# A change to a kernel

A Trainium2 kernel in raw Bass. Each change is traced through the code before it is run; then its result is given, and at the end why.

## The inputs

From the reference program:

~~~python
D_MODEL = 1024
BATCH = 1
SEQ = 512
DEPTH = 2
F_WIDTH = D_MODEL
F_GROUP_DIM = 128
F_GROUPS = F_WIDTH // F_GROUP_DIM
RET_HEADS = 4
RET_DK = D_MODEL // RET_HEADS
RET_DV = D_MODEL // RET_HEADS
RET_QK = RET_HEADS * RET_DK
RET_V = RET_HEADS * RET_DV
CHUNK = 128
ROPE_BASE = 10000.0
DECAY_OFFSET_FWD = 0.0
DECAY_OFFSET_BWD = 0.5
D_FF = 2816
CONV_WIDTH = 3
N_MOD = 6
EPS = 1e-6
IN_SIZES = (F_WIDTH, RET_QK, RET_QK, RET_V, RET_V, D_MODEL, D_MODEL)
D_IN = F_WIDTH + 2 * RET_QK + 2 * RET_V + 2 * D_MODEL
DEPTH_2 = 1
CTX_LEN = 256
GRID_W = 64
N_MOD_2 = 9
M_HEADS = 4
M_HD = 128
M_W = M_HEADS * M_HD
CONV_W = 3
POOL_WINDOWS = (2, 4, 8, 16)
POOL_GROUPS = len(POOL_WINDOWS)
POOL_W = 512
POOL_GW = POOL_W // POOL_GROUPS
MIX_W = M_W + POOL_W
M_COLS = 3 * M_W + 4 * M_HEADS
IN_COLS = M_COLS + POOL_W
_drawn_inputs = setup_inputs
def setup_inputs(seed=0):
    out = dict(first_inputs(seed))
    for name, value in second_inputs(seed + 1).items():
        if name != "x":
            out[name + "_2"] = value
    return out
def setup_inputs(seed=0):
    import zlib
    import numpy as np
    out = dict(_drawn_inputs(seed))
    spreads = {}
    factors = {'norm1_g': 6.387,
     'norm2_g': 5.009,
     'conv_b': 5.343,
     'conv_b_2': 3.691,
     'i_bias_2': 8.0,
     'head_norm_2': 4.978}
    for name, (base, spread) in spreads.items():
        noise = np.random.default_rng([zlib.crc32(name.encode()), seed]).standard_normal(out[name].shape)
        drawn = base * np.exp(spread * noise) if base else spread * noise
        out[name] = __import__('jax').numpy.asarray(drawn.astype(out[name].dtype))
    for name, factor in factors.items():
        out[name] = (out[name] * factor).astype(out[name].dtype)
    return out
~~~

## The kernel

This version passes the check below. Parts that the changes do not touch are left out, as marked.

~~~python
from contextlib import ExitStack
import numpy as np
import concourse.bass as bass
from concourse import mybir
F32 = mybir.dt.float32
F32R = mybir.dt.float32r
ALU = mybir.AluOpType
ACT = mybir.ActivationFunctionType
S = 512
C = 256
D = 1024
DT = 8
# ... lines 13 to 20 left out
PCOLS = {}
# ... lines 22 to 25 left out
    PCOLS[_name] = _at
    _at += _n
NP = _at
MODS = [("ada", 0, v, t) for t in range(8) for v in (1, 0)] + \
# ... lines 30 to 39 left out
    def __init__(self, name, sem, plan, step=1):
        self.name, self.sem, self.step, self.n = name, sem, step, 0
# ... lines 42 to 44 left out
    def up(self, *names):
        self.n += self.step
        for name in names:
            self.value[name] = self.n
        return self.step
    def at(self, name):
        return 1 if self.dry else self.value[name]
class Lane:
# ... lines 53 to 55 left out
    def wait_ge(self, signal, *name):
        value = signal.at(name)
        if self.passed.get(signal.name, 0) < value:
            self.passed[signal.name] = value
            self.e.wait_ge(signal.sem, value)
class Ring:
# ... lines 62 to 66 left out
    def wait(self, lane, i):
        if self.freed[i] is not None:
            signal, was = self.freed[i]
            lane.wait_ge(signal, *was)
    def hand(self, i, signal, *freed):
        self.freed[i] = (signal, freed)
    def take(self, lane, name, signal, *freed):
        i = self.n % self.size
        self.n += 1
        self.wait(lane, i)
        before = self.freed[i]
        self.freed[i] = (signal, freed)
        self.place[name] = i, before and (before[0].name, before[1])
        return i
# ... lines 81 to 85 left out
    def of(self, *name):
        return self.place[name][0] if name in self.place else 0
    def before(self, *name):
        return self.place[name][1] if name in self.place else None
class Walk:
    def __init__(self, load=None, work=None):
        self.load, self.work = load, work
        self.n, self.d, self.done = 16, 0, {("ada", 0, 0), ("ada", 0, 1)}
# ... lines 94 to 98 left out
        which, l, v, t = MODS[m]
# ... lines 100 to 126 left out
    def beside(self):
        self.ticks += 1
        some, of = self.pace
# ... lines 130 to 137 left out
def program(nc, ws, wm, xT, cT, params, cond, consts, sel_d, out, plan):
# ... lines 139 to 141 left out
    with ctx:
        def signal(name, step=1):
            signals[name] = Signal(name, ctx.enter_context(nc.semaphore(f"s_{name}")), plan, step)
            return signals[name]
        def sb(name, shape, dt=F32, stack=None):
            return (stack or ctx).enter_context(nc.sbuf_tensor(name, shape, dt))
        mm = signal("mm")
        whi, hi, ev, sq = (signal(n) for n in ("whi", "hi", "ev", "sq"))
        wlo, lo, dv, ssq, modv = (signal(n) for n in ("wlo", "lo", "dv", "ssq", "modv"))
# ... lines 151 to 157 stand in the diff
        WH = sb("WH", [128, NW, 1024], F32R)
        WL = sb("WL", [128, NW, 1024], F32R)
        HH = sb("HH", [128, DT, S], F32R)
        HL = sb("HL", [128, DT, S], F32R)
# ... lines 162 to 165 left out
        X = sb("X", [128, DT, S])
        Z = sb("Z", [128, DT, S])
        SCR = sb("SCR", [128, 7, S])
        SSQ = sb("SSQ", [128, S])
        PAR = sb("PAR", [128, NP])
# ... lines 171 to 173 left out
        V4 = sb("V4", [128, 8])
        HM = sb("HM", [128, 4])
        OC = sb("OC", [128, 3])
        IDN = sb("IDN", [128, 128])
# ... lines 178 to 180 left out
        RC = sb("RC", [128, 8])
# ... lines 182 to 187 left out
        CB = sb("CB", [128, 2, 1024], stack=st1)
# ... lines 189 to 196 left out
        ZC = sb("ZC", [128, DT, C], stack=st2)
# ... lines 198 to 202 left out
        PS = [ctx.enter_context(nc.psum_tensor(f"ps{i}", [128, S], F32)) for i in range(8)]
        STAT, DEN = PS[6], PS[7]
        banks = Ring("banks", 6, plan)
# ... lines 206 to 209 left out
        def SA(*name):
            return SCR[:, sa.of(*name), :]
        def SD(*name):
            return SCR[:, 4 + sd.of(*name), :]
        def SW(*name):
            return SCR[:, sw.of(*name), :]
# ... lines 216 to 222 stand in the diff
            return GH[:, i, 0:n], GL[:, i, 0:n]
        def hx(k, n=S):
            return HH[:, k, 0:n], HL[:, k, 0:n]
# ... lines 226 to 232 left out
        def xx(t):
            return X[:, t, :]
# ... lines 235 to 315 left out
        def tensor(e):
# ... lines 317 to 342 left out
            def done(inst, *names):
                inst.then_inc(mm.sem, mm.up(*names))
                for name in names:
                    upto[name] = cur["n"]
            def take_bank(name, freed_by, *freed):
                return PS[banks.take(pe, name, freed_by, *freed)]
            def lin(name, nk, spec, mov, o, ready=None, bg=True, lows=lo):
                for k in range(nk):
                    if ready:
                        pe.wait_ge(lows, *ready(k))
# ... lines 353 to 407 left out
            def warm(n):
                pe.wait_ge(dv, "ones")
                i = banks.n % 6
                banks.wait(pe, i)
                for _ in range(n):
                    e.matmul(PS[i][:, :], ONR[:, 0:1].to_broadcast([128, 128]), ONR[:, 0:1].to_broadcast([128, S]), start=True, stop=True)
            def rms_first(k, n, oc, last):
                if k not in IN_TURN:
                    pe.wait_ge(*added_by(k, last))
                    stat_free()
                    for t in range(n // 128):
                        inst = e.matmul(STAT[:, t:t + 1], SSQ[:, t * 128:t * 128 + 128], OC[:, oc:oc + 1], start=True, stop=True)
                    done(inst, ("ss", k))
                    return
                pe.wait_ge(*(added_by(k, last - 1) if last > 1 else (sq, "sq", k, 0)))
                stat_free()
                for t in range(n // 128):
                    e.matmul(STAT[:, t:t + 1], SSQ[:, t * 128:t * 128 + 128], OC[:, oc:oc + 1],
                             start=t == 0, stop=False, skip_group_check=True)
                pe.wait_ge(sq, "sq", k, last)
                for t in range(n // 128):
# ... lines 429 to 434 stand in the diff
                pe.wait_ge(power, k)
                pe.wait_ge(idn_in, "idn")
                for t in range(n // 128):
                    inst = spread(V4[:, 4 + t:5 + t], t)
                done(inst, ("bc", k))
                stat["free"] = (freed_by, freed)
            def token_mix(l):
# ... lines 442 to 449 stand in the diff
                def channel_dft(g, *held):
                    p = take_bank(("cd", l, g), lo, "cd", l, g)
                    pe.wait_ge(dv, "zero", l)
# ... lines 453 to 455 left out
                    for t in range(4):
                        cc = slice(0, 66) if t < 2 else slice(128, 194)
                        mm3(p[:, t * 66:t * 66 + 66], uh[:, t * 128:t * 128 + 128], ul[:, t * 128:t * 128 + 128],
                            CH[:, cc], CL[:, cc], t == 0, False, skip_group_check=True)
                    inst = mm3(p[0:2, 132:198], uh[:, 512:514], ul[:, 512:514], CH[:, 0:66], CL[:, 0:66], False, True,
                               skip_group_check=True)
                    done(inst, ("cd", l, g), *held)
                def gate(what, base, n):
# ... lines 464 to 470 stand in the diff
                    if g < 8:
                        p = take_bank(("u", l, g), ev, "u", l, g)
                        lin(("u", l, g), 8, lambda k: ("w_in", l, k * 128, g * 128), hx, p[:, :])
                    else:
                        gate("gf", 40, g - 8)
# ... lines 476 to 486 left out
                for q in range(4):
                    p = take_bank(("f", l, q), lo, "f", l, q)
# ... lines 489 to 595 left out
            def conv_ffn(l):
# ... lines 597 to 607 left out
                def up(c):
                    p = take_bank(("up", l, c), dv, "up", l, c)
                    lin(("up", l, c), 8, lambda k: ("ffn_up", l, k * 128, c * 128), hx, p[:, :])
                for half in range(2):
                    for jj in range(11):
                        j0 = half * 11 + jj
                        if j0 == 0:
                            pair = [take_bank(("up", l, c), dv, "up", l, c) for c in (0, 22)]
# ... lines 616 to 662 left out
            def out_alone(j, more):
                k = ("ao", j, 0)
                walk.need("mod", 0, 3 * j + 2)
                pe.wait_ge(idn_in, "idn")
# ... lines 667 to 673 left out
                def tile_sum(t):
                    a = ("an",) + more
                    pe.wait_ge(*((ssq, "pair", a, t) if t < 6 else (sq, "sq", a, t)))
# ... lines 677 to 802 left out
            def columns_of_gates():
                stat_free()
                pe.wait_ge(dv, "scans")
                pe.wait_ge(idn_in, "idn")
# ... lines 807 to 811 left out
            def running_max(h, d):
                if h == 0:
                    stat_free()
                elif h == 1:
                    banks.wait(pe, 2 + d)
# ... lines 817 to 838 left out
            def score_bank(*name):
                n = SCORES[name]
                if n < 2:
                    banks.wait(pe, 4 + n % 2)
# ... lines 843 to 864 left out
            def sums(h, c):
                if c == 0:
                    if h == 0:
                        for d in range(2):
                            banks.wait(pe, d)
                        pe.wait_ge(modv, "m", len(MODS) - 1)
# ... lines 871 to 874 left out
                for d in range(2):
# ... lines 876 to 882 left out
                    inst = e.matmul(DEN[0:2, a:b], ROW[:, d, :], el, start=False, stop=c == 5 and d == 1,
                                    skip_group_check=True)
# ... lines 885 to 892 left out
            def head_sums(h):
                pe.wait_ge(sq, "hn", h)
# ... lines 895 to 938 left out
            def early(*units):
# ... lines 940 to 1016 left out
        def scalar(e):
            act = Lane(e)
            at = {"w": 0}
            def weights(name=None, ahead=AHEAD):
                want = -1 if name is None else upto.get(name, -1)
                while at["w"] <= min(want + ahead, len(chunks) - 1):
                    i = at["w"]
                    src, wh, _ = low_stage(i)
                    if split_done(i)[0] is wlo and chunks[i][0][0] == "poolm":
                        at["w"] += 1
                        continue
                    if i >= NW:
                        act.wait_ge(mm, "w", i - NW)
                    of = folded_weights(i)
                    if of:
                        act.wait_ge(pw, "wsum", *of)
                        e.activation(wh[:, 0:512], SD("wsum", *of), ACT.Copy)
                        e.activation(wh[:, 512:1024], src[:, 512:1024], ACT.Copy).then_inc(whi.sem, whi.up(("w", i)))
                    else:
                        act.wait_ge(landed[i % NS], "w", i)
                        if chunks[i][0][0] == "w_middle" and chunks[i][0][1]:
                            act.wait_ge(mm, "yr", 0, 7)
                        elif chunks[i][0][0] == "w_q" and chunks[i][0][1] == 0:
                            act.wait_ge(mm, "og", 3)
                        e.activation(wh, src, ACT.Copy).then_inc(whi.sem, whi.up(("w", i)))
                    at["w"] += 1
            def mod_load(m):
                b, w = mod_buffer(m)
                act.wait_ge(*mod_freed(mod_before(m)))
                e.dma_start(w, wm[m]).then_inc(modl[b].sem, modl[b].up(("m", m)))
            def mod_work(m, d):
                which, l, v, d = MODS[m]
                if which == "cond":
# ... lines 1050 to 1052 left out
                    e.activation(CB[:, d, :], w, ACT.Silu).then_inc(ev.sem, ev.up(("cond", d)))
            walk = Walk(load=mod_load, work=mod_work)
            def high(dst, src, *name, **more):
                e.activation(dst, src, ACT.Identity if "bias" in more else ACT.Copy, **more).then_inc(hi.sem, hi.up(name))
            def take(name, freed_by, *freed):
                return SCR[:, sa.take(act, name, freed_by, *freed), :]
            def square(k, t, src, n, first=False):
                if first:
                    if k in FIRST_SQUARE:
# ... lines 1062 to 1068 stand in the diff
                    affine_one(k, t, n, dst, bias)
            def affine_one(k, t, n, dst, bias):
                act.wait_ge(dv, "aff", k, t)
                high(dst(t)[0], SD("aff", k, t)[:, 0:n], "h", k, t, bias=bias(t))
            def token_mix(l):
# ... lines 1074 to 1078 left out
                k = ("n1", l)
                if l:
                    act.wait_ge(mm, "up", l - 1, 43)
                for t in range(DT):
                    affine_one(k, t, S, hx, lambda t: MOD[:, l, t:t + 1])
                    weights((k, t), ahead=0 if l and 3 < t < 6 else 1)
                if l == 0:
                    mod_load(16)
# ... lines 1087 to 1093 left out
                early = EARLY[l]
                weights(("u", l, early - 1))
                walk.tick()
                def copy_u(g):
                    U = take(("U", l, g), dv, "fold", l, g)
                    act.wait_ge(mm, "u", l, g)
                    e.activation(U, bank("u", l, g)[:, :], ACT.Copy).then_inc(ev.sem, ev.up(("u", l, g)))
# ... lines 1101 to 1116 left out
                def gate_out(what, n):
                    T = Z[:, n, :] if what == "gf" else take((what, l, n), lo, "mg", l, n)
                    if what == "gf":
# ... lines 1120 to 1122 left out
                for g in range(min(early, 4)):
                    copy_u(g)
                for g in range(2):
                    fold_high(g)
                    if early > 4:
                        copy_u(4 + g)
                for j in range(8):
                    g = early + j
# ... lines 1131 to 1138 stand in the diff
                        fold_high(j + 2)
                for q in range(4):
                    weights(("f", l, q), ahead=1)
                    act.wait_ge(mm, "f", l, q)
# ... lines 1143 to 1145 left out
                for n in range(8):
                    if n >= early:
                        gate("gf", n)
                    weights(("yf", l, n))
                    T = take(("yb", l, n), dv, "ysum", l, n)
# ... lines 1151 to 1161 left out
                def part_b(h, first=None, second=None):
# ... lines 1163 to 1180 left out
                    for t in range(2):
# ... lines 1182 to 1185 left out
                        e.activation(T, bank("g", l, h, t)[:, :], ACT.Silu).then_inc(ev.sem, ev.up(("g", l, h, t)))
                def part_c(h):
# ... lines 1188 to 1191 left out
                    if (l, h) != (1, 3):
                        a = 1408 + (h + 1) % 4 * 896
                        e.dma_start(MASK, consts[:, a:a + 896]).then_inc(mask_in.sem, mask_in.up(("mask", (4 * l + h + 1) // 4, (h + 1) % 4)))
# ... lines 1195 to 1233 left out
            def conv_ffn(l):
# ... lines 1235 to 1242 left out
                for half in range(2):
                    for jj in range(11):
# ... lines 1245 to 1248 left out
                        for c in (j0, 22 + j0):
# ... lines 1250 to 1254 left out
                            e.activation(T, bank("up", l, c)[:, :], ACT.Identity, scale=par("cw", (l * 3 + 1) * 44 + c),
                                         bias=par("cb", l * 44 + c)).then_inc(ev.sem, ev.up(("up", l, c)))
# ... lines 1257 to 1304 left out
            def out_alone(j, more):
                k = ("ao", j, 0)
                walk.need("mod", 0, 3 * j + 2)
                def bring(t):
                    act.wait_ge(mm, "xs", k, t)
                    e.activation(X[:, t, :], bank("xs", k, t)[:, :], ACT.Copy).then_inc(ev.sem, ev.up(("out+", k, t)))
# ... lines 1311 to 1331 left out
            def swiglu(who, f, half, n, zt):
# ... lines 1333 to 1336 left out
                for jj in range(11):
                    pair = jj == 0 and half == 0
# ... lines 1339 to 1342 left out
                    T = take(("sa", who, half, jj), low_by(who), "shid", who, half, jj)[:, 0:n]
                    act.wait_ge(mm, "sa", who, half, jj)
                    e.activation(T, bank("sa", who, half, jj)[:, 0:n], ACT.Silu).then_inc(ev.sem, ev.up(("sa", who, half, jj)))
                    if not pair:
# ... lines 1347 to 1351 left out
                for nn in range(8):
# ... lines 1353 to 1355 left out
                    if half == 0:
                        if who == "c" and nn == 0:
                            act.wait_ge(modv, "m", len(MODS) - 1)
                        e.activation(zt(nn), bank("sd", who, 0, nn)[:, 0:n], ACT.Copy).then_inc(ev.sem, ev.up(("sd", who, 0, nn)))
# ... lines 1360 to 1373 stand in the diff
            conv_ffn(1)
            walk.need("mod", 0, 8)
            walk.behind.append(closing_norm())
            walk.pace = (3, 4)
            swiglu("c", 0, 0, C, zc)
# ... lines 1379 to 1386 left out
            swiglu("c", 0, 1, C, zc)
            def context_norms():
                yield from ada_out(0, 1, C, xc, (1, 1))
                act.wait_ge(mm, "sb", "c", 1, 10)
                yield from ada_norm(1, 1, C, hc)
# ... lines 1392 to 1419 left out
            for h in range(NH):
                weights(("uc", h))
                parts = (("ux", S, h * 768 + 256), ("uc", C, h * 768))
                for part, (name, n, a) in enumerate(parts):
                    T = take((name, h), lo, "u", h, part)[:, 0:n]
                    act.wait_ge(mm, "uc", h)
                    e.activation(T, bank(name, h)[:, 0:n], ACT.Identity, scale=par("cw2", 4 + h),
                                 bias=par("cb2", h)).then_inc(ev.sem, ev.up((name, h)))
                if h == NH - 1:
                    weights(("v2c", 1))
                for part, (name, n, a) in enumerate(parts):
                    T = SA(name, h)[:, 0:n]
                    act.wait_ge(dv, name, h)
                    e.activation(T, T, ACT.Silu).then_inc(ev.sem, ev.up(("silu", h, part)))
                    act.wait_ge(ev, "silu", h, part)
# ... lines 1435 to 1464 left out
            def exponents(h, c):
                for d in range(2):
# ... lines 1467 to 1474 left out
                    before = sw.before("e", h, c, d)
                    if before:
                        act.wait_ge(signals[before[0]], *before[1])
# ... lines 1478 to 1485 left out
            def weigh(h, c):
                for d in range(2):
# ... lines 1488 to 1490 left out
                    if n >= 4:
                        act.wait_ge(mm, "sum", *WEIGHED_OF[n - 4])
                    high(GH[:, 14 + n % 4, 0:b - a], SW("e", h, c, d)[:, 0:b - a], "e", h, c, d)
            def denominators(h):
                act.wait_ge(mm, "sum", h, 5, 1)
# ... lines 1496 to 1500 left out
            def normalize(h, d):
                act.wait_ge(mm, "nb", h, d)
                T = SCR[:, 5 + sn.take(act, ("dn", h, d), *((lo, "mix", h) if d == 0 else (dv, "hh", h))), :]
                e.activation(T, STAT[:, :], ACT.Copy).then_inc(ev.sem, ev.up(("nb", h, d)))
                if d:
                    act.wait_ge(dv, "hh", h)
                    act.wait_ge(mm, "ss", ("hn", h - 1) if h else ("an", 1, 1))
                    e.activation(SSQ[:, :], SN("dn", h, 0), ACT.Square).then_inc(sq.sem, sq.up(("hn", h)))
# ... lines 1509 to 1568 left out
            for nn in range(8):
# ... lines 1570 to 1574 left out
                e.activation(Z[:, nn, :], PS[WOB[nn]][:, :], ACT.Copy).then_inc(ev.sem, ev.up(("wo", nn)))
# ... lines 1576 to 1584 left out
        def vector(e):
            dve = Lane(e)
            at = {"w": 0}
            def weights(name=None, ahead=AHEAD):
                want = -1 if name is None else upto.get(name, -1)
                while at["w"] <= min(want + ahead, len(chunks) - 1):
                    i = at["w"]
                    src, wh, wl = low_stage(i)
                    of = folded_weights(i)
                    if chunks[i][0][0] == "poolm":
                        if split_done(i)[0] is wlo:
                            dve.wait_ge(landed[i % NS], "w", i)
                            dve.wait_ge(mm, "w", i - NW)
                            e.tensor_copy(wh, src).then_inc(wlo.sem, wlo.up(("w", i)))
                    elif of:
                        T = take(("wsum", *of), wlo, "w", i)
                        dve.wait_ge(whi, "w", i)
                        e.tensor_tensor(wl[:, 0:512], T, wh[:, 0:512].bitcast(F32), ALU.subtract)
                        e.tensor_tensor(wl[:, 512:1024], src[:, 512:1024], wh[:, 512:1024].bitcast(F32), ALU.subtract).then_inc(
                            wlo.sem, wlo.up(("w", i)))
                    elif chunks[i][0][0] == "w_middle":
                        part = slice(64, 128)
                        dve.wait_ge(whi, "w", i)
                        e.tensor_tensor(wl[part, :], src[part, :], wh[part, :].bitcast(F32), ALU.subtract).then_inc(
                            wlo.sem, wlo.up(("w", i)))
                    else:
                        dve.wait_ge(whi, "w", i)
                        e.tensor_tensor(wl, src, wh.bitcast(F32), ALU.subtract).then_inc(wlo.sem, wlo.up(("w", i)))
                    at["w"] += 1
            def mod_work(m, d):
# ... lines 1615 to 1618 left out
                if which == "ada":
                    dve.wait_ge(ev, "silu")
                    bias, res = par("adab", l * 48 + v * 8 + t), MOD[:, l, v * 8 + t:v * 8 + t + 1]
                else:
                    dve.wait_ge(ev, "cond", d)
# ... lines 1624 to 1632 left out
                for i, (a, b, products) in enumerate(parts):
                    if i:
                        dve.wait_ge(modv, "m", m, d, 0)
                    e.tensor_tensor_reduce(out=products, in0=a, in1=b, scale=1.0, scalar=res if i else bias, op0=ALU.mult,
                                           op1=ALU.add, accum_out=res).then_inc(
# ... lines 1638 to 1641 left out
            def take(name, freed_by, *freed):
                return SCR[:, 4 + sd.take(dve, name, freed_by, *freed), :]
# ... lines 1644 to 1650 left out
            def add_square(k, t, n):
                dve.wait_ge(sq, "sq", k, t)
                if t > 1:
                    s, name = added_by(k, t - 1)[0], added_by(k, t - 1)[1:]
                    dve.wait_ge(s, *name)
                e.tensor_tensor(SSQ[:, 0:n], SSQ[:, 0:n], SA("sq", k, t)[:, 0:n], ALU.add).then_inc(
                    ssq.sem, ssq.up(("sum", k, t)))
            def pair_of_squares(k, t, n):
                A = SA("sq", k, t) if t else SSQ
                dve.wait_ge(sq, "sq", k, t + 1)
                e.tensor_tensor(A[:, 0:n], A[:, 0:n], SA("sq", k, t + 1)[:, 0:n], ALU.add).then_inc(
                    ssq.sem, ssq.up(("pair", k, t)))
# ... lines 1663 to 1670 stand in the diff
                if k not in IN_TURN and added_by(k, 7)[0] is ssq:
                    add_square(k, 7, n)
            def affine(k, n, src, dst, a_col, b_col, *more):
                for _ in affine_steps(k, n, src, dst, a_col, b_col):
                    pass
            def affine_steps(k, n, src, dst, a_col, b_col, at_once=False):
                def low_part(t):
                    low_of(dst(t)[1], SD("aff", k, t)[:, 0:n], dst(t)[0], b_col(t), ALU.add, "h", k, t)
                for t in range(DT):
                    T = take(("aff", k, t), lo, "h", k, t)[:, 0:n]
                    dve.wait_ge(mm, "bc", k)
                    made(e.scalar_tensor_tensor(out=T, in0=src(t), scalar=a_col(t), in1=STAT[:, 0:n], op0=ALU.mult,
# ... lines 1683 to 1685 left out
                    if t == DT - 1 and not at_once:
# ... lines 1687 to 1691 left out
            def scale_of(k, mod, gain):
                made(e.scalar_tensor_tensor(out=AB[:, :], in0=mod, scalar=1.0, in1=gain, op0=ALU.add, op1=ALU.mult), "ab", k)
            def token_mix(l):
# ... lines 1695 to 1697 left out
                k = ("n1", l)
                if l:
                    dve.wait_ge(modv, "ada", l, 1)
                    scale_of(k, MOD[:, l, 8:16], par("n1", l * 8, 8))
                    rms_first(k, S)
                    dve.wait_ge(dv, "ab", k)
                    steps = affine_steps(k, S, xx, hx, lambda t: AB[:, t:t + 1], lambda t: MOD[:, l, t:t + 1])
                    for t in range(DT):
# ... lines 1706 to 1713 stand in the diff
                    for m in range(1, 4):
                        mod_work(m, 0)
                    steps = affine_steps(k, S, xx, hx, lambda t: AB[:, t:t + 1], lambda t: MOD[:, l, t:t + 1], True)
                    for t in range(DT):
                        dve.wait_ge(modv, "m", 2 * t)
                        made(e.scalar_tensor_tensor(out=AB[:, t:t + 1], in0=MOD[:, 0, 8 + t:9 + t], scalar=1.0,
                                                    in1=par("n1", t), op0=ALU.add, op1=ALU.mult), "ab", k, t)
# ... lines 1721 to 1723 left out
                        if 1 < t + 1 < DT:
                            mod_work(2 * t + 2, 0)
                        elif t == 0:
                            weights((k, 0), ahead=0)
                        next(steps)
# ... lines 1729 to 1734 stand in the diff
                    dve.wait_ge(mm, "dn", l - 1, 1, 7)
                for T in (GHf, GLf):
                    for a in (16 * S, 0):
# ... lines 1738 to 1745 left out
                early = EARLY[l]
                weights(("u", l, early - 1))
                walk.tick()
                def fold(g):
                    U = SA("U", l, g)
                    W = take(("fold", l, g), lo, "uf", l, g)
                    dve.wait_ge(ev, "u", l, g)
                    e.tensor_tensor(W[:, 1:256], U[:, 1:256], U[:, 511:256:-1], ALU.add)
# ... lines 1754 to 1787 left out
                for n in range(8):
# ... lines 1789 to 1791 left out
                    A, B = bank("ya", l, n), SA("yb", l, n)
# ... lines 1793 to 1797 left out
                    dve.wait_ge(ev, "gf", l, n)
                    dve.wait_ge(dv, "ysum", l, n)
                    made(e.tensor_tensor(Z[:, n, :], T, Z[:, n, :], ALU.mult), "yf", l, n)
                def part_a(h):
                    for w in range(2):
# ... lines 1803 to 1807 left out
                        B = take(("ropeB", l, h, w, 0), dv, "rot", l, h, w, 0)
                        As = [take(("ropeA", l, h, w, half), lo, "qk", l, h, w, half) for half in range(2)]
                        for half, A in enumerate(As):
                            if half:
                                B = take(("ropeB", l, h, w, 1), dv, "rot", l, h, w, 1)
# ... lines 1813 to 1845 left out
                def part_d(h):
                    for t in range(2):
                        T = SA("g", l, h, t)
                        dve.wait_ge(sq, "sq", ("r", l, h), t)
# ... lines 1850 to 1898 left out
            def conv_ffn(l):
# ... lines 1900 to 1911 left out
                for half in range(2):
                    for jj in range(11):
# ... lines 1914 to 1928 left out
                        A, B = SA("up", l, j0), SA("up", l, 22 + j0)
# ... lines 1930 to 2030 left out
            def swiglu(who, f, half, n, zt):
# ... lines 2032 to 2039 left out
                for jj in range(11):
                    pair = jj == 0 and half == 0
# ... lines 2042 to 2046 left out
                    T = SA("sa", who, half, jj)[:, 0:n]
# ... lines 2048 to 2055 left out
                for nn in range(8):
                    step("sd", who, half, nn)
                    if half:
# ... lines 2059 to 2061 left out
                        made(e.tensor_tensor(z, bank("sd", who, 1, nn)[:, 0:n], z, ALU.add), "sd", who, 1, nn)
                        if 0 < nn - late < 7:
                            add_square(("ao", {"c": 0, "x": 0, "y": 2}[who], 1 if who == "c" else 0), nn - late, n)
            e.memset(OC[:, 0:1], 1.0 / 1024).then_inc(dv.sem, dv.up(("oc0",)))
# ... lines 2066 to 2071 stand in the diff
            made(e.memset(ONR[:, :].bitcast(F32), 1.0), "ones")
            token_mix(0)
            conv_ffn(0)
            token_mix(1)
# ... lines 2076 to 2079 left out
            swiglu("c", 0, 0, C, zc)
# ... lines 2081 to 2087 left out
            swiglu("c", 0, 1, C, zc)
            def context_norms():
                yield from ada_out(0, 1, 0.5, C, zc, xc, (1, 1))
# ... lines 2091 to 2220 left out
            def normalize(h, d):
                T = SN("dn", h, d)
                dve.wait_ge(ev, "nb", h, d)
                dve.wait_ge(mm, "sum", h, 5, 1)
                made(e.tensor_tensor(T, PS[2 * (h % 2) + d][:, :], T, ALU.mult), "nrm", h, d)
                if d:
                    A = SN("dn", h, 0)
# ... lines 2228 to 2235 left out
            def head_norm(h):
                A = SN("dn", h, 0)
                dve.wait_ge(mm, "bc", ("hn", h))
                dve.wait_ge(sq, "hn", h)
# ... lines 2240 to 2316 left out
        def gpsimd(e):
            pool = Lane(e)
            def root(k, n):
# ... lines 2320 to 2322 left out
                if NORMS.index(k):
                    pool.wait_ge(mm, "bc", NORMS[NORMS.index(k) - 1])
                e.tensor_tensor(V4[:, 4:4 + nt], V4[:, 0:nt], HM[:, 0:nt], ALU.pow).then_inc(power.sem, power.up((k,)))
            def add_square(k, t):
                pool.wait_ge(sq, "sq", k, t)
                if t > 1:
                    s, name = added_by(k, t - 1)[0], added_by(k, t - 1)[1:]
                    pool.wait_ge(s, *name)
                e.tensor_tensor(SSQ[:, :], SSQ[:, :], SA("sq", k, t), ALU.add).then_inc(pssq.sem, pssq.up(("sum", k, t)))
            def out_one(j, col, n, xt, t):
# ... lines 2333 to 2335 left out
                e.tensor_tensor(xt(t), xt(t), T, ALU.add).then_inc(padd.sem, padd.up(("out+", k, t)))
            def out(j, col, n, xt):
                root(("ao", j, col), n)
                for t in range(0, DT, 2):
# ... lines 2340 to 2346 left out
            def weight_sums(l, n):
                i = upto["yf", l, n]
                w = stage[:, i % NS, :]
                before = sd.before("wsum", l, n)
                if before:
                    pool.wait_ge(signals[before[0]], *before[1])
# ... lines 2353 to 2358 stand in the diff
                    weight_sums(l, n)
                scores_low(l, 0)
                for h in range(NH):
# ... lines 2362 to 2366 left out
            def context_norm():
                root(("an", 0, 1), C)
            def closing_norm():
# ... lines 2370 to 2373 left out
                for t in range(DT):
                    if t % 2:
                        add_square(("an", 0, 0), t)
# ... lines 2377 to 2436 left out
        def sync(e):
            sp = Lane(e)
            nch = len(chunks)
            def mod_load(m):
                b, w = mod_buffer(m)
                if m >= 6:
                    sp.wait_ge(modv, "m", mod_before(m))
                e.dma_start(w, wm[m]).then_inc(modl[b].sem, modl[b].up(("m", m)))
            def load(i):
# ... lines 2446 to 2470 stand in the diff
                        e.dma_start(xc(t), cT[t]).then_inc(c_in.sem, c_in.up(("c",)))
                if i == select_at:
                    sp.wait_ge(lo, "h", ("an", 1, 1), 7)
                    e.dma_start(SEL, sel_d).then_inc(sel_in.sem, sel_in.up(("sel",)))
                    e.dma_start(TAB[:, 1024:1280], consts[:, 4992:5248]).then_inc(sel_in.sem, sel_in.up(("sel",)))
                    for g in range(4):
                        e.dma_start(reciprocal(g), consts[:, 5248 + 512 * g:5760 + 512 * g]).then_inc(sel_in.sem, sel_in.up(("sel",)))
                load(i)
            for t in range(DT):
                s = out_added(("ao", 2, 0), t)
# ... lines 2481 to 2487 stand in the diff
                 ("n1", 1), *[("r", 1, h) for h in range(NH)], ("n2", 1),
                 ("an", 0, 1), ("fin",), ("an", 0, 0), ("ao", 0, 0), ("an", 1, 0), ("ao", 0, 1), ("an", 1, 1),
                 *[("hn", h) for h in range(NH)], ("ao", 1, 0), ("an", 2, 0), ("ao", 2, 0)]
        IN_TURN = {("n1", 0), ("n1", 1), ("n2", 0), ("n2", 1), ("ao", 1, 0), ("an", 2, 0), ("ao", 2, 0),
                   ("r", 0, NH - 1), ("r", 1, NH - 1)}
        FIRST_SQUARE = {k: before for before, k in zip(NORMS, NORMS[1:])}
        SLOTS_FREE = {("c", 0): ("dn", 1, 1, 7), ("x", 0): ("sd", "c", 0, 7), ("x", 1): ("sd", "x", 0, 7),
                      ("c", 1): ("sd", "x", 1, 7), ("y", 0): ("sum", 3, 5, 1), ("y", 1): ("sd", "y", 0, 7)}
# ... lines 2496 to 2498 left out
        def added_by(k, t):
            if k in TILE_SUMS:
                return (ssq, "pair", k, t - 1) if t % 2 and t < 7 else (mm, "sum", k, t)
            return (pssq if k == ("an", 0, 0) and t % 2 else ssq), "sum", k, t
# ... lines 2503 to 2515 left out
def constants():
# ... lines 2517 to 2527 left out
    for h in range(4):
        gf = 1 - 2.0 ** -(5.0 + h)
# ... lines 2530 to 2548 left out
    for g, win in enumerate((2, 4, 8, 16)):
# ... lines 2550 to 2556 left out
        count = box.sum(1)
        poolm[g] = (box - np.diag(count)).T
        c[:, 5248 + 512 * g:5760 + 512 * g] = 1 / count
    return c, sel.reshape(GATE_ROWS, 1024), dft.astype(np.float32), poolm.astype(np.float32)
def kernel(x, c, norm1_g, norm2_g, ada_w, ada_b, w_in, w_fourier, w_ret, w_out, ffn_up, conv_w, conv_b,
           ffn_down, final_g, c_2, ctx_2, c_ctx_2, w_mod_2, b_mod_2, norm_pre_2, norm_post_2,
# ... lines 2563 to 2566 left out
    A = lambda a: np.ascontiguousarray(a)
    consts, sel, dft, poolm = constants()
    gate = np.zeros((1024, 128), np.float32)
    w2 = A(w_in_2)[0]
# ... lines 2571 to 2576 stand in the diff
    cols = lambda a: A(a).reshape(-1, 128).T
    put("n1", cols(norm1_g))
    put("n2", cols(norm2_g))
    put("adab", cols(ada_b))
# ... lines 2581 to 2590 left out
    for d in range(2):
        P[32 * d:32 * d + 4, PCOLS["ib"]] = A(i_bias_2)[0, d]
        P[32 * d:32 * d + 4, PCOLS["fb"]] = A(f_bias_2)[0, d]
    wf = A(w_fourier).reshape(2, 8, 128, 1024)
# ... lines 2595 to 2599 left out
    src = {"w_in": A(w_in), "w_rows": A(wf[:, :, :64]).reshape(2, 512, 1024), "w_mirror": mirror.reshape(2, 512, 1024),
           "w_middle": middle, "w_ret": A(w_ret), "w_out": A(w_out), "ffn_up": A(ffn_up),
           "ffn_down": A(ffn_down), "ada_w": A(ada_w), "w_mod": A(w_mod_2), "ffn_w_in": A(ffn_w_in_2)[0],
           "ffn_w_out": A(ffn_w_out_2)[0], "w_in2": A(w_in_2), "w_out2": A(w_out_2), "w_q": A(w_q_2)[0],
           "w_k": A(w_k_2)[0], "pool_w": A(pool_w_2)[0], "gate": gate[None], "dft": dft[None], "poolm": poolm}
# ... lines 2605 to 2611 stand in the diff
        program(nc, t["ws"], t["wm"], t["xT"], t["cT"], t["params"], t["cond"], t["consts"], t["sel"], out, plan)
        return nc
    plan = Plan()
    build(plan)
# ... lines 2616 to 2618 left out
    ws = np.zeros((len(chunks), 128, 1024), np.float32)
    for i, specs in enumerate(chunks):
        for b, (name, l, r, q) in enumerate(specs):
            ws[i, :, b * 128:b * 128 + 128] = src[name][l, r:r + 128, q:q + 128]
    every = lambda a: np.broadcast_to(A(a).reshape(1, 1024), (128, 1024))
    wm = np.empty((len(MODS), 128, 1024), np.float32)
    for i, (which, l, v, t) in enumerate(MODS):
        if which == "cond":
            wm[i] = every((c_2, c_ctx_2)[t])
# ... lines 2628 to 2634 stand in the diff
    return A(o.reshape(D, S).T).reshape(1, S, D)
~~~

## The check

Each version is built for the chip and then run in the instruction-level simulator with its race detector on. The run must end, and the outputs must be finite and agree with the reference within bounds. A version can fail by a data race, a semaphore race, a deadlock, NaN or inf, wrong values, a read of memory that it has not written, or a refusal by the build. The simulator fills memory that was never written with NaN and refuses most reads of bytes that still belong to an earlier tile.

## Change 1, to the kernel above

~~~diff
--- before.py
+++ after.py
@@ -151,7 +151,8 @@
         plo, pssq, power, padd, pw = (signal(n) for n in ("plo", "pssq", "pow", "padd", "pw"))
         landed = [signal(f"ws{i}", 16) for i in range(NS)]
         modl = [signal(f"md{i}", 16) for i in range(6)]
-        x_in = [signal(f"x{t}", 16) for t in range(DT)]
+        x_in = [signal(f"x{t}", 16) for t in range(DT // 2)]
+        par2_in = signal("par2", 16)
         par_in, cond_in, idn_in, dft_in, c_in, rope_in, sel_in, mask_in, stored = (
             signal(n, 16) for n in ("par", "cond", "idn", "dft", "c", "rope", "sel", "mask", "out"))
         stage = sb("stage", [128, NS, 1024])
@@ -216,7 +217,7 @@
         def SN(*name):
             return SCR[:, 5 + sn.of(*name), :]
         def bank(*name):
-            return PS[banks.of(*name)]
+            return PS[7] if name == ("u", 0, 6) else PS[banks.of(*name)]
         def par(name, i, n=1):
             return PAR[:, PCOLS[name] + i:PCOLS[name] + i + n]
         def slot(i, n=S):
@@ -429,6 +430,14 @@
                     inst = e.matmul(STAT[:, t:t + 1], SA("sq", k, last)[:, t * 128:t * 128 + 128], OC[:, oc:oc + 1],
                                     start=False, stop=True, skip_group_check=True)
                 done(inst, ("ss", k))
+            def first_sums():
+                k = ("n1", 0)
+                for i, (T, *ready) in enumerate(((SSQ, ssq, "sum", k, 3), (SA("sq", k, 6), ssq, "pair", k, 6))):
+                    pe.wait_ge(*ready)
+                    for c in range(4):
+                        inst = e.matmul(STAT[:, c:c + 1], T[:, c * 128:c * 128 + 128], OC[:, 0:1],
+                                        start=i == 0 and c == 0, stop=i == 1, skip_group_check=True)
+                done(inst, ("ss", k))
             def spread(col, t):
                 return e.matmul(STAT[:, t * 128:t * 128 + 128], col.to_broadcast([128, 128]), IDN[:, :], start=True, stop=True)
             def rms_last(k, n, freed_by, *freed):
@@ -442,8 +451,12 @@
                 walk.whole = True
                 walk.need("ada", l, 0)
                 walk.need("ada", l, 1)
-                warm(4)
-                rms_first(("n1", l), S, 0, 7)
+                if l:
+                    warm(4)
+                    rms_first(("n1", l), S, 0, 7)
+                else:
+                    warm(22)
+                    first_sums()
                 warm(4)
                 rms_last(("n1", l), S, dv, "aff", ("n1", l), 7)
                 warm(4)
@@ -464,7 +477,7 @@
                     p = take_bank((what, l, n), ev, what, l, n)
                     lin((what, l, n), 8, lambda k: ("w_in", l, k * 128, (base + n) * 128), hx, p[:, :])
                 early = EARLY[l]
-                tiles = [take_bank(("u", l, g), ev, "u", l, g) for g in range(early)]
+                tiles = [take_bank(("u", l, g), ev, "u", l, g) for g in range(min(early, 6))] + [PS[7]] * (early - 6)
                 several([("u", l, g) for g in range(early)], lambda g, k: ("w_in", l, k * 128, g * 128), hx, tiles, ("n1", l))
                 for j in range(8):
                     g = early + j
@@ -1062,7 +1075,8 @@
                         act.wait_ge(mm, "ss", FIRST_SQUARE[k])
                     e.activation(SSQ[:, 0:n], src, ACT.Square).then_inc(sq.sem, sq.up(("sq", k, t)))
                 else:
-                    T = take(("sq", k, t), *((mm, "ss", k) if k in IN_TURN and t == (1 if k[0] == "r" else 7) else added_by(k, t)))
+                    T = take(("sq", k, t), *((mm, "ss", k) if k in IN_TURN and t == (1 if k[0] == "r" else 7) or k == ("n1", 0) and t == 6
+                                             else added_by(k, t)))
                     e.activation(T[:, 0:n], src, ACT.Square).then_inc(sq.sem, sq.up(("sq", k, t)))
             def affine(k, n, dst, bias):
                 for t in range(DT):
@@ -1131,8 +1145,10 @@
                     if g < 8:
                         weights(("u", l, g))
                         walk.tick()
-                        copy_u(g)
+                        copy_u(min(g, 6 + j))
                     else:
+                        if early == 7 and j == 1:
+                            copy_u(7)
                         gate("gf", g - 8)
                     dft_high(j)
                     if j + 2 < 8:
@@ -1360,14 +1376,15 @@
                     else:
                         act.wait_ge(dv, "sd", who, 1, nn)
                         square(("ao", {"c": 0, "x": 0, "y": 2}[who], 1 if who == "c" else 0), nn, zt(nn), n, first=nn == 0)
-            for t in range(4, DT):
-                e.dma_start(X[:, t, :], xT[t]).then_inc(x_in[t].sem, x_in[t].up(("x",)))
-            for t in range(DT):
-                act.wait_ge(x_in[t], "x")
+            for i in (1, 3):
+                e.dma_start(X[:, 2 * i:2 * i + 2, :].rearrange("p a b -> p (a b)"), xT[i]).then_inc(x_in[i].sem, x_in[i].up(("x",)))
+            act.wait_ge(dv, "hm")
+            e.activation(RC[:, 0:4], HM[:, :], ACT.Silu)
+            for t in FIRST_ORDER:
+                act.wait_ge(x_in[t // 2], "x")
                 square(("n1", 0), t, X[:, t, :], S, first=t == 0)
-                if t == 6:
-                    act.wait_ge(cond_in, "cond")
-                    e.activation(CB[:, 0, :], CB[:, 0, :], ACT.Silu).then_inc(ev.sem, ev.up(("silu",)))
+            act.wait_ge(cond_in, "cond")
+            e.activation(CB[:, 0, :], CB[:, 0, :], ACT.Silu).then_inc(ev.sem, ev.up(("silu",)))
             token_mix(0)
             conv_ffn(0)
             token_mix(1)
@@ -1663,8 +1680,7 @@
             def rms_first(k, n):
                 nt = n // 128
                 dve.wait_ge(mm, "ss", k)
-                if NORMS.index(k):
-                    dve.wait_ge(power, NORMS[NORMS.index(k) - 1])
+                dve.wait_ge(power, NORMS[NORMS.index(k) - 1] if NORMS.index(k) else "one")
                 sums = DEN if k in TILE_SUMS else STAT
                 made(e.tensor_scalar(V4[:, 0:nt], sums[:, 0:nt], EPS, None, ALU.add), "eps", k)
             def last_square(k, n):
@@ -1706,8 +1722,10 @@
                         next(steps)
                         weights((k, t), ahead=0 if 3 < t < 7 else 1)
                 else:
-                    for t in range(1, 7):
-                        add_square(k, t, S)
+                    for t in FIRST_ORDER[1:6]:
+                        dve.wait_ge(sq, "sq", k, t)
+                        e.tensor_tensor(SSQ[:, :], SSQ[:, :], SA("sq", k, t), ALU.add).then_inc(ssq.sem, ssq.up(("sum", k, t)))
+                    pair_of_squares(k, 6, S)
                     dve.wait_ge(par_in, "par")
                     mod_work(0, 0)
                     rms_first(k, S)
@@ -1729,6 +1747,7 @@
                         if 1 < t + 1 < DT:
                             mod_work(2 * t + 3, 0)
                         weights((k, t), ahead=1)
+                    dve.wait_ge(par2_in, "par")
                 if l == 0:
                     low(CL[:, :], DFTF, CH[:, :], "dft")
                 else:
@@ -2066,6 +2085,7 @@
             e.memset(OC[:, 1:2], 1.0 / 256).then_inc(dv.sem, dv.up(("oc1",)))
             e.memset(OC[:, 2:3], 1.0 / 128).then_inc(dv.sem, dv.up(("oc2",)))
             e.memset(HM[:, :], -0.5).then_inc(dv.sem, dv.up(("hm",)))
+            e.memset(V4[:, :], 1.0).then_inc(dv.sem, dv.up(("v4",)))
             for d in range(2):
                 for i in range(2):
                     e.memset(ROW[:, d, i:i + 1].bitcast(F32), float(d == i)).then_inc(dv.sem, dv.up(("row",)))
@@ -2353,6 +2373,8 @@
                 pool.wait_ge(landed[i % NS], "w", i)
                 e.tensor_tensor(SD("wsum", l, n), w[:, 0:512], w[:, 512:1024], ALU.add)
                 e.tensor_tensor(w[:, 512:1024], w[:, 0:512], w[:, 512:1024], ALU.subtract).then_inc(pw.sem, pw.up(("wsum", l, n)))
+            pool.wait_ge(dv, "v4")
+            e.tensor_tensor(V4[:, 4:8], V4[:, 0:4], HM[:, :], ALU.pow).then_inc(power.sem, power.up(("one",)))
             for l in range(2):
                 root(("n1", l), S)
                 for n in range(8):
@@ -2446,25 +2468,30 @@
                 if i >= NS:
                     sp.wait_ge(*split_done(i - NS))
                 e.dma_start(stage[:, i % NS, :], ws[i]).then_inc(landed[i % NS].sem, landed[i % NS].up(("w", i)))
-            for t in range(4):
-                e.dma_start(X[:, t, :], xT[t]).then_inc(x_in[t].sem, x_in[t].up(("x",)))
+            for i in (0, 2):
+                e.dma_start(X[:, 2 * i:2 * i + 2, :].rearrange("p a b -> p (a b)"), xT[i]).then_inc(x_in[i].sem, x_in[i].up(("x",)))
+            e.dma_start(PAR[:, 0:128], params[:, 0:128]).then_inc(par_in.sem, par_in.up(("par",)))
             e.dma_start(CB[:, 0, :], cond).then_inc(cond_in.sem, cond_in.up(("cond",)))
-            e.dma_start(PAR[:, :], params).then_inc(par_in.sem, par_in.up(("par",)))
-            for m in range(6):
-                mod_load(m)
-                if m == 1:
-                    e.dma_start(IDN[:, :], consts[:, 0:128]).then_inc(idn_in.sem, idn_in.up(("idn",)))
+            mod_load(0)
+            mod_load(1)
+            e.dma_start(IDN[:, :], consts[:, 0:128]).then_inc(idn_in.sem, idn_in.up(("idn",)))
             load(0)
-            for i in range(1, 6):
+            mod_load(2)
+            mod_load(3)
+            load(1)
+            mod_load(4)
+            mod_load(5)
+            for i in range(2, 7):
                 load(i)
-                mod_load(2 * i + 4)
-                mod_load(2 * i + 5)
+                mod_load(2 * i + 2)
+                mod_load(2 * i + 3)
+            e.dma_start(PAR[:, 128:NP], params[:, 128:NP]).then_inc(par2_in.sem, par2_in.up(("par",)))
             e.dma_start(DFTF, consts[:, 128:384]).then_inc(dft_in.sem, dft_in.up(("dft",)))
             e.dma_start(TAB[:, 896:1920], consts[:, 384:1408]).then_inc(rope_in.sem, rope_in.up(("rope",)))
             e.dma_start(MASK, consts[:, 1408:2304]).then_inc(mask_in.sem, mask_in.up(("mask", 0, 0)))
             context_at = upto.get(("o", 1, 7), 0) + NS + 1
             select_at = upto.get(("gates",), 0) + NS + 1
-            for i in range(6, nch):
+            for i in range(7, nch):
                 if i == context_at:
                     sp.wait_ge(mm, "o", 1, 7)
                     for t in range(DT):
@@ -2481,7 +2508,8 @@
                 sp.wait_ge(*s)
                 e.dma_start(out[t], X[:, t, :]).then_inc(stored.sem, stored.up(("out",)))
             sp.wait_ge(stored, "out")
-        EARLY = [6, 2]
+        EARLY = [7, 2]
+        FIRST_ORDER = (0, 1, 4, 5, 2, 3, 6, 7)
         BESIDE_OG = [2, 3, 4]
         BESIDE_V2 = [2, 1, 1, 2, 2, 2, 2, 1]
         NORMS = [("n1", 0), *[("r", 0, h) for h in range(NH)], ("n2", 0),
@@ -2571,6 +2599,7 @@
     for q in range(4):
         gate[:, 32 * q:32 * q + 4] = w2[:, 1536 + 4 * q:1540 + 4 * q]
     P = np.zeros((128, NP), np.float32)
+    assert PCOLS["adab"] + 96 == 128
     def put(name, a, at=0):
         a = A(a)
         P[:, PCOLS[name] + at:PCOLS[name] + at + a.shape[1]] = a
@@ -2605,7 +2634,7 @@
     def build(plan):
         nc = bacc.Bacc("TRN2", target_bir_lowering=False, num_devices=1, dynamic_dma_scratch_size=1024)
         n = len(plan.chunks) or 1024
-        ins = {"ws": (n, 128, 1024), "wm": (len(MODS), 128, 1024), "cond": (128, 1024), "xT": (8, 128, S), "cT": (8, 128, C), "params": (128, NP),
+        ins = {"ws": (n, 128, 1024), "wm": (len(MODS), 128, 1024), "cond": (128, 1024), "xT": (4, 128, 2 * S), "cT": (8, 128, C), "params": (128, NP),
                "consts": consts.shape, "sel": sel.shape}
         t = {k: nc.dram_tensor(k, v, F32, kind="ExternalInput").ap() for k, v in ins.items()}
         out = nc.dram_tensor("out", (8, 128, S), F32, kind="ExternalOutput").ap()
@@ -2628,7 +2657,7 @@
         else:
             a = v * 1024 + t * 128
             wm[i] = src["ada_w" if which == "ada" else "w_mod"][l, :, a:a + 128].T
-    arrays = {"ws": ws, "wm": wm, "xT": A(A(x)[0].T).reshape(8, 128, S), "cT": A(A(ctx_2)[0].T).reshape(8, 128, C),
+    arrays = {"ws": ws, "wm": wm, "xT": A(A(x)[0].T).reshape(4, 2, 128, S).transpose(0, 2, 1, 3).reshape(4, 128, 2 * S), "cT": A(A(ctx_2)[0].T).reshape(8, 128, C),
               "params": P, "cond": A(every(c)), "consts": consts, "sel": sel}
     r = run_bass_kernel_spmd(nc, [arrays], core_ids=[0])
     o = r.results[0]["out"]
~~~

### Trace

1. Hunks in order.
 - `x_in` shrinks to four signals; `par2_in` is added.
 - `bank("u",0,6)` becomes `PS[7]`.
 - `first_sums` is new on PE, writing STAT from SSQ and `SA("sq",k,6)`.
 - Layer 0 uses `warm(22)` and `first_sums`.
 - `tiles` takes six ring banks plus `PS[7]`.
 - The SA slot of square 6 is freed by `mm "ss"`.
 - ACT copies use `min(g, 6 + j)`, with `copy_u(7)` at j=1.
 - ACT loads X pairs 1 and 3, runs a Silu of HM into RC, and squares in `FIRST_ORDER`; the CB Silu moves after the squares.
 - DVE `rms_first` waits on power "one".
 - The DVE loop of SSQ adds is rewritten, followed by `pair_of_squares(k, 6, S)`.
 - DVE waits on `par2_in`.
 - V4 gets a memset, and Pool runs a dummy pow into V4[4:8].
 - The SP queue is reordered, with seven early stage loads.
 - `EARLY[0]` goes from 6 to 7 and `FIRST_ORDER` is added.
 - An assert covers columns 0 to 127 of PAR; xT becomes (4,128,1024) on device and host.

2. X loads. SP issues i=0,2 and ACT i=1,3, each `X[:, 2*i:2*i+2, :]` flattened to 1024 columns. The host array is `reshape(4, 2, 128, S).transpose(0, 2, 1, 3)`, so row i holds tiles 2i and 2i+1 side by side per partition. ACT waits `x_in[t // 2]` before each square. Tile 5 maps to pair 2, loaded by SP. Layout and waits agree.

3. Squares on ACT. Square 0 goes into SSQ. The takes are 1, 4, 5, 2, 3, 6, 7 over four SA slots: slots 0, 1, 2, 3, then 0, 1, 2 if the ring starts at zero. Square 3 reuses the slot of 1, whose release is `ssq "sum",k,1`; square 6 waits sum 4; square 7 waits sum 5. All three names are raised, since `FIRST_ORDER[1:6]` is (1,4,5,2,3). Squares 6 and 7 are released by `mm "ss"`, after PE has read slot 6 and the pair add has read slot 7. The slot accounting is sound.

4. The DVE adds. The removed call was `add_square(k, t, S)`, which carries two waits: `dve.wait_ge(sq, "sq", k, t)` and, for t above 1, a wait on `added_by(k, t - 1)`, the previous add's own ssq increment. The new body is `dve.wait_ge(sq, "sq", k, t)` and then `e.tensor_tensor(SSQ[:, :], SSQ[:, :], SA("sq", k, t), ALU.add)`. The second wait is gone. Is the chain through SSQ ordered some other way?
 - First trip, t=1: it reads SSQ written by ACT's square 0. sq of tile 1 is later on ACT, so that read is ordered. It writes SSQ and raises ssq to 1.
 - Second trip, t=4: it waits sq of tile 4 only. ACT's square 4 takes fresh slot 1 with nothing to wait for, so its increment can come before the t=1 add has finished. The t=4 add reads and rewrites the SSQ columns that the t=1 add is writing, with no wait on ssq 1.
 - Third trip, t=5: the same, with fresh slot 2.
 - Fourth trip, t=2: the same, with fresh slot 3.
 - Last trip, t=3: ACT waited for sum 1 before square 3, so sq 3 implies sum 1, but not the add of tile 2 just before it.
So four successive links of a read-modify-write chain lack a semaphore.

5. Does engine order close it? The Trainium skill's VectorE page says that the pipeline drain between DVE operations is not a data-visibility fence, and that a same-engine read-after-write with no semaphore was measured stale in the last columns. The adds are consecutive datapath instructions; only sequencer waits lie between them. Elsewhere this kernel waits on its own engine's signal for such links: `dve.wait_ge(dv, "ysum", l, n)` before the Z product, `dve.wait_ge(modv, "m", m, d, 0)` between halves of a reduction, and `act.wait_ge(ev, "silu", h, part)` on ACT. Nothing printed closes the link here, so this is an unordered write and read of SSQ.

6. `pair_of_squares(k, 6, S)` adds slot 7 into slot 6. It waits sq of tile 7, which follows square 6 on ACT, and it does not touch SSQ. PE waits sum 3 and then pair 6, both increasing values of ssq. That step itself is ordered.

7. `first_sums`: SSQ gives columns 0 to 3 of STAT. Only i=0, c=0 carries `start=True`, which clears the bank's bits; columns 1 to 3 then overwrite, and the i=1 round accumulates. `warm(22)` has waited "ones", raised after OC's memset on the same dv signal. No earlier STAT user is visible. Legal.

8. `PS[7]` for u6. `copy_u` runs 0..3, then 4 and 5, then 6 at j=0 and 7 at j=1, the same SA sequence as with early 6. PE at j=0 computes u7 into a ring bank. Gates gf 0..6 fall in j=1..7, and gf 7 is picked up by `if n >= early`. The next DEN user comes well after u6 was copied and consumed. The matching PE lines after the f loop are left out.

9. V4 and RC. The memset raises dv "v4", later than "hm", so Pool's pow reads written V4 and HM. DVE's eps write waits power "one". ACT's RC write waits "hm"; 4 columns fit in RC's 8, and later ACT increments publish it. No conflict shows in the printed lines.

10. SP order. Mod loads 6..15 come from 2i+2 and 2i+3 for i=2..6, none missing. Load 6 waits at most for an early split, and with seven u tiles the chunk for tile t is (7t+6)//8, reaching 6 at t=6. Mods 14 and 15 are used in the t=6 trip, after the early splits, so no cycle appears. PAR from column 128 is loaded after these, and DVE waits for it at the end of the affine loop. Columns n1 and adab lie below 128, if n1 precedes adab as the assert suggests; that table is left out.

11. Weighing. The one fault that stands is the SSQ chain of step 4. It is met in the first microseconds, before any output, and no schedule adds the missing order. Wrong numbers could follow on silicon, but the race detector would stop on it first. The forecast is a data race on SSQ between consecutive DVE adds; doubt remains only on whether the detector treats same-engine VectorE operations as ordered, and the kernel's own self-waits argue against that.

Verdict before the run: it fails with a data race (chance of passing: 13 in 100).

### Result

The version failed with a data race.

~~~text
RaceCondition: Single-core race (core 0)
READ(SSQ) without proper synchronization with prior op WRITE(SSQ) which is DVE instruction #11, but this READ is only synchronized with DVE instructions through #4.
Prior Instruction I-21312 : DVE TensorTensor wait:S[s_sq]>=2 out=[dt.float32@SSQ_set:[[512, 128], [1, 512]]] in=[dt.float32@SSQ_set:[[512, 128], [1, 512]], dt.float32@SCR_set:[[3584, 128], [1, 512]]] op=AluOpType.add  update:S[s_ssq]++1
Current Instruction I-21314 : DVE TensorTensor wait:S[s_sq]>=3 out=[dt.float32@SSQ_set:[[512, 128], [1, 512]]] in=[dt.float32@SSQ_set:[[512, 128], [1, 512]], dt.float32@SCR_set+512:[[3584, 128], [1, 512]]] op=AluOpType.add  update:S[s_ssq]++1
~~~

## Trying a fix

Step 4 found it. The message's I-21312 (s_sq >= 2) is the tile 1 add, DVE instruction #11; I-21314 (s_sq >= 3) is the tile 4 add, synchronized with DVE only through #4. All four links need the previous add's ssq wait, in FIRST_ORDER.

~~~diff
--- before.py
+++ after.py
@@ -1723,6 +1723,8 @@
                         weights((k, t), ahead=0 if 3 < t < 7 else 1)
                 else:
-                    for t in FIRST_ORDER[1:6]:
+                    for before, t in zip(FIRST_ORDER, FIRST_ORDER[1:6]):
                         dve.wait_ge(sq, "sq", k, t)
+                        if before:
+                            dve.wait_ge(ssq, "sum", k, before)
                         e.tensor_tensor(SSQ[:, :], SSQ[:, :], SA("sq", k, t), ALU.add).then_inc(ssq.sem, ssq.up(("sum", k, t)))
                     pair_of_squares(k, 6, S)
~~~

The pairs are (0,1), (1,4), (4,5), (5,2), (2,3), so every add after the first waits for an increment that DVE has already issued; no cycle arises. Square 0 needs no ssq wait, as sq of tile 1 covers it. No space or slot changes. The run stopped early, so the new u6 bank, the split PAR load and the reordered queue remain untested, with several of their lines left out; a hidden fault there is the main risk. Chance of passing: 79 in 100.

The patched version deadlocked.

~~~text
DeadlockException: Deadlock detected!
simulate(): machine quiescent with 10 timeline(s) still parked — deadlock:
  Core 0: ACT waits for DVE, DVE waits for ACT.
  Core 0: ACT is stuck at I-17336 (Activation, kernel.py:1114): s_dv (Sem107) is 38 and must be >= 39. DVE I-21506 (TensorCopy, kernel.py:1776) would add 1, but comes 6 instructions after I-21499, where DVE is stuck; 925 more instructions would add to it.
  Core 0: DVE is stuck at I-21499 (TensorTensor, kernel.py:1629): s_whi (Sem101) is 10 and must be >= 11. ACT I-17338 (Activation, kernel.py:1054) would add 1, but comes 1 instruction after I-17336, where ACT is stuck; 520 more instructions would add to it.
  Core 0: PE is stuck at I-422 (EventSemaphore, just before kernel.py:337): s_ev (Sem103) is 8 and must be >= 9. ACT I-17336 (Activation, kernel.py:1114) would add 1, but ACT is stuck at it; 458 more instructions would add to it.
[cut]
~~~

### A second try, on top of the first

The SSQ race is gone; a deadlock that it hid shows. Counting one silu and seven copies gives s_ev 8, so I-17336 is copy_u(7). Its slot waits for fold 3, s_dv 39, which likely I-21506 raises. DVE stands earlier, at I-21499, splitting chunk 10: s_whi 11. ACT's I-17338 raises that just after copy_u(7), likely the weights call opening gate("gf", 0). PE likely waits at gf 2, whose bank 0 held u 7. With early 6, j=1 called weights and walk.tick before copy_u(7); with 7, the added lines put the copy before both. The repair is to restore that order. Calling weights alone first would leave any tick behind the copy, so copy_u(7) moves after the gate. gf 0 uses bank 2 and Z, so it needs neither that copy nor an SA slot.

~~~diff
--- before.py
+++ after.py
@@ -1148,7 +1148,7 @@
                         copy_u(min(g, 6 + j))
                     else:
+                        gate("gf", g - 8)
                         if early == 7 and j == 1:
                             copy_u(7)
-                        gate("gf", g - 8)
                     dft_high(j)
                     if j + 2 < 8:
~~~

ACT should now raise s_whi 11 before waiting for fold 3, so DVE can split chunk 10 and reach the fold; copy_u(7) then frees bank 0 for gf 2. The SA order is unchanged, since gf writes Z. The new risk is that gf 0 waits for something behind u 7, but its bank 2 was freed by copy_u(2). Later use of PS[7] and the late gf 7 are still unrun, which keeps some doubt. Chance of passing: 77 in 100.

The patched version passed the check.

The run confirms that the SSQ waits and ACT's new order pass the check together; it was not run on a chip. Both faults are cured. Moving `copy_u(7)` behind the whole gate gives up starting that copy before gf 0's output. The tries guessed at left-out lines for the gate's `weights` call, its tick, bank 2, and PE's place at gf 2.

## Why change 1 failed

The rule comes from the message and the Trainium skill's VectorE page: DVE program order and the drain do not make a same-engine read-after-write safe. Before the change, `add_square` protected the chain with `dve.wait_ge(s, *name)`.

The second fault is a cycle of waits. An engine issues in its own order, so ACT may not put a copy that waits for a DVE fold ahead of the weight split that DVE needs before that fold. Before the change, trip j=1 called `weights(("u", l, 7))` ahead of `copy_u(7)`, which gave that order. The change leaves that call in trip j=0 and puts `copy_u(7)` ahead of the gate of j=1; that the gate's own `weights` call raises s_whi 11, and that DVE makes its matching split before fold 3, is inferred from the message, as those lines are left out.

Harm of the SSQ fault on a chip is unclear: the page measured stale tails and stale scalars, not a full-width 512-column add over the same columns (not run). The cycle rests on semaphore waits alone, so the order of ACT and DVE would block a chip as well.

The trace in hindsight. The forecast was right. Step 4 decided it: it found the dropped ssq wait and the t=1 to t=4 link, the very pair in the message, and its four unguarded links recount correctly. Step 5 supplied the rule.

The first try's run shows that step 11's "The one fault that stands" was too narrow. Step 8 compared the order of the SA slots, but did not ask whether ACT may run `copy_u(7)` before it splits chunk 10. Step 10 looked for a cycle in the SP queue and the early splits, and the cycle lay later, between ACT and DVE at j=1.

The message's SCR offsets 0 and 512 confirm step 3's slots 0 and 1, which had rested on the ring starting at zero. The doubt in step 11, whether the detector orders same-engine VectorE operations, is settled: it did not take these two adds as ordered without a wait.

Steps 8 and 10 rest partly on left-out lines (the PE lines after the f loop, the parameter table, the weight order). The patched version passed the check with the new u6 bank, the split PAR load and the reordered queue in it, though no run tested any of these alone.

To carry over. When a helper that accumulates into one buffer is inlined or reordered, check that each add still waits for the previous add to complete, by that add's semaphore, by a signal ordered after it or by an explicit drain, since VectorE program order does not make its read-after-write safe; and when a copy moves to another trip of a loop, check that the splits which the other engine needs first still stand ahead of it.
